# A change to a kernel

A Trainium2 kernel in raw Bass. Each change is traced through the code before it is run; then its result is given, and at the end why.

## The inputs

From the reference program:

~~~python
D_MODEL = 1024
BATCH = 1
SEQ = 256
DEPTH = 2
HEAD_DIM = 64
H_A = 4
H_B = 4
H_C = 8
D_MIX = (H_A + H_B + H_C) * HEAD_DIM
IDX_HEADS = 8
IDX_DIM = 64
TOPK_MAX = 256
DILATIONS = ((128, 1), (512, 4), (2048, 16))
Q_BLOCK = 128
D_FF = 2816
N_MOD = 9
IN_COLS = 3 * D_MIX + IDX_HEADS * IDX_DIM + IDX_DIM + IDX_HEADS
EPS = 1e-6
kernel_name = 'hybrid_dsa_stickbreak_dilated_macaron_adaln'
_drawn_inputs = setup_inputs
def setup_inputs(seed: int = 0) -> dict:
    key = jax.random.key(seed)
    ks = jax.random.split(key, 24)
    f32 = jnp.float32
    L, D = DEPTH, D_MODEL
    def nrm(k, shape, scale):
        return jax.random.normal(k, shape, f32) * scale
    def gain(k, shape):
        return 1.0 + 0.05 * jax.random.normal(k, shape, f32)
    return {
        'x': nrm(ks[0], (BATCH, SEQ, D), 1.0),
        'c': nrm(ks[1], (BATCH, D), 1.0),
        'w_ada': nrm(ks[2], (L, D, N_MOD * D), 0.5 * D ** -0.5),
        'b_ada': nrm(ks[3], (L, N_MOD * D), 0.02),
        'norm_ffn1': gain(ks[4], (L, D)),
        'w_gate1': nrm(ks[5], (L, D, D_FF), D ** -0.5),
        'w_up1': nrm(ks[6], (L, D, D_FF), D ** -0.5),
        'w_down1': nrm(ks[7], (L, D_FF, D), D_FF ** -0.5),
        'norm_mix': gain(ks[8], (L, D)),
        'w_in': nrm(ks[9], (L, D, IN_COLS), D ** -0.5),
        'qn_a': gain(ks[10], (L, HEAD_DIM)),
        'kn_a': gain(ks[11], (L, HEAD_DIM)),
        'qn_c': gain(ks[12], (L, HEAD_DIM)),
        'kn_c': gain(ks[13], (L, HEAD_DIM)),
        'g_out': gain(ks[14], (L, D_MIX)),
        'w_out': nrm(ks[15], (L, D_MIX, D), D_MIX ** -0.5),
        'norm_ffn2': gain(ks[16], (L, D)),
        'w_gate2': nrm(ks[17], (L, D, D_FF), D ** -0.5),
        'w_up2': nrm(ks[18], (L, D, D_FF), D ** -0.5),
        'w_down2': nrm(ks[19], (L, D_FF, D), D_FF ** -0.5),
    }
def setup_inputs(seed=0):
    import zlib
    import numpy as np
    out = dict(_drawn_inputs(seed))
    spreads = {}
    factors = {'norm_ffn1': 3.479,
     'qn_a': 6.543,
     'kn_a': 7.548,
     'qn_c': 5.5,
     'kn_c': 6.939,
     'norm_ffn2': 4.286}
    for name, (base, spread) in spreads.items():
        noise = np.random.default_rng([zlib.crc32(name.encode()), seed]).standard_normal(out[name].shape)
        drawn = base * np.exp(spread * noise) if base else spread * noise
        out[name] = jnp.asarray(drawn.astype(out[name].dtype))
    for name, factor in factors.items():
        out[name] = (out[name] * factor).astype(out[name].dtype)
    return out
~~~

## The kernel

This version passes the check below. Parts that the changes do not touch are left out, as marked.

~~~python
from contextlib import ExitStack
import numpy as np
import concourse.bass as bass
from concourse import mybir
F32 = mybir.dt.float32
F32R = mybir.dt.float32r
BF16 = mybir.dt.bfloat16
I32 = mybir.dt.int32
ALU = mybir.AluOpType
ACT = mybir.ActivationFunctionType
AX_X = mybir.AxisListType.X
P = 128
HD = 64
H_A, H_B, H_C, H_I = 4, 4, 8, 8
DILATIONS = ((128, 1), (512, 4), (2048, 16))
EPS = 1e-6
NEG = -1e30
TAKEN = -3e38
CW = 256
NSLOT = 3
N_MOD = 9
GRP = 4
# ... lines 23 to 26 left out
def build(nc, x, c, w_ada, b_ada, norm_ffn1, w_gate1, w_up1, w_down1, norm_mix, w_in, qn_a, kn_a, qn_c, kn_c,
          g_out, w_out, norm_ffn2, w_gate2, w_up2, w_down2, out):
    _, S, D = x.shape
    L = w_in.shape[0]
    FF = w_gate1.shape[2]
    KT = D // P
    TT = S // P
    NF = FF // CW
    FT = FF // P
    HALF = 512
    TOPK = min(256, S // 4)
# ... lines 38 to 45 stand in the diff
    OUT_CHUNKS = [(0, 1), (1, 1), (2, 1), (3, 1), (4, 2), (6, 2)]
    U_FFN = (0, NF + NC // NSLOT + len(OUT_CHUNKS) // NSLOT)
    U_IN = NF
    U_OUT = NF + NC // NSLOT
    U_LAYER = U_FFN[1] + NF
    ADA_L = N_MOD * D // CW
    AHEAD = 2 * D // CW
    MID = ADA_L - 3 * NF
    CT = CW // P
# ... lines 55 to 60 left out
    v_in, v_out, v_ada = map(wide, (w_in, w_out, w_ada))
# ... lines 62 to 64 left out
    with ctx:
        def sb(name, shape, dt=F32):
            return ctx.enter_context(nc.sbuf_tensor(name, shape, dt))
        def sem(name):
            return ctx.enter_context(nc.semaphore(name))
# ... lines 70 to 72 left out
        ada = sb("ada", [P, 2, KT, CW])
# ... lines 74 to 76 left out
        hhi = sb("hhi", [P, KT, S], F32R)
# ... lines 78 to 84 stand in the diff
        vs = sb("vs", [P, TT, D])
# ... lines 86 to 92 stand in the diff
        ones = sb("ones", [P, P])
        heads1 = sb("heads1", [P, P])
# ... lines 95 to 97 left out
        pT = sb("pT", [P, TT, GRP, P])
        eb = sb("eb", [P, GRP * (S + P)])
        guhi = sb("guhi", [P, 2 * S], F32R)
# ... lines 101 to 107 stand in the diff
        colL = sb("colL", [P, KT, 13])
        qkg = sb("qkg", [P, L, 4])
        qkgL = sb("qkgL", [P, 4])
# ... lines 111 to 113 left out
        var = sb("var", [P, TT, 4])
# ... lines 115 to 130 stand in the diff
        z0 = zf[:, 0:GRP * S].rearrange("p (h s) -> p h s", h=GRP)
# ... lines 132 to 140 left out
        distf = xn[:, 0, 0:S]
        ge0 = xn[:, 0, S:2 * S]
        tmpf = xn[:, 0, 2 * S:3 * S]
        maskC = xn[:, 0, 3 * S:4 * S]
        PS = [ctx.enter_context(nc.psum_tensor(f"bank{i}", [P, HALF], F32)) for i in range(8)]
        DB = PS[0:4]
        GB, UB0, UB1, SB_ = PS[4], PS[5], PS[6], PS[7]
        PROJ = [PS[0], PS[1], PS[7]]
        EVEN, ODD, SSB, TRB, PVB = PS[3], PS[4], PS[2], PS[5], PS[6]
        raw_full = [sem(f"raw_full{k}") for k in range(NSLOT)]
        hi_full = [sem(f"hi_full{k}") for k in range(NSLOT)]
        split_done = [sem(f"split_done{k}") for k in range(NSLOT)]
        ada_full = [sem(f"ada_full{k}") for k in range(2)]
        ada_used = [sem(f"ada_used{k}") for k in range(2)]
        acc_ready = sem("acc_ready")
        modc_done = sem("modc_done")
# ... lines 157 to 176 left out
        gate_ready = sem("gate_ready")
# ... lines 178 to 186 left out
        proj_act = sem("proj_act")
        proj_dve = sem("proj_dve")
        sq_ready = sem("sq_ready")
        ssq_done = sem("ssq_done")
        rqk_ready = sem("rqk_ready")
        pair_done = sem("pair_done")
        rel_read = sem("rel_read")
        rel_used = sem("rel_used")
# ... lines 195 to 201 stand in the diff
        o_read = sem("o_read")
        ln_ready = sem("ln_ready")
        log1m_ready = sem("log1m_ready")
        cum_done = sem("cum_done")
# ... lines 206 to 222 stand in the diff
            return P * (int(job[-1]) + 1)
        def logits_of(job):
            return LG[SOFT.index(job) % 2][:, 0:GRP * width(job)].rearrange("p (h s) -> p h s", h=GRP)
        def chunk_cols(w, n=CW):
            return w[:, :].rearrange("p (k n) -> p k n", k=8)[:, :, 0:n]
        def at_cols(start, n):
# ... lines 229 to 234 stand in the diff
            return ADA_PRE + l * ADA_TURNS[slot] + n
        MODC_PRE = AHEAD // 2
        MODC_L = NF + 1 + NF
        ACC_L = NF + MID + NF
        NB = 3
# ... lines 240 to 242 left out
        def _(sp):
# ... lines 244 to 252 left out
            def fill(slot, use, dst, src, waited=False):
                if not waited:
                    sp.wait_ge(split_done[slot], use + 1)
                sp.dma_start(dst, src).then_inc(raw_full[slot], 16)
            def ffn(l, base, wg, wu, wd):
                with sp.Fori(0, NF) as i:
                    use, k0, f0, r0 = (sp.snap(v) for v in (turn(l, base) + i, l * KT, i * CW, l * FT + i * 2))
# ... lines 260 to 276 stand in the diff
                ffn(l, U_FFN[1], v_gate2, v_up2, v_down2)
            for t in range(TT):
                sp.wait_ge(x_ready, NB * TT * L + t + 1)
                sp.dma_start(out_v[:, t, :], xs[:, t, :]).then_inc(x_out, 16)
            sp.wait_ge(x_out, 16 * TT)
# ... lines 282 to 305 left out
        def _(act):
# ... lines 307 to 326 left out
            def copy_gate(l, n):
                act.wait_ge(gate_done, nth(l, NB, n + 1))
                for half in range(2):
                    act.activation(gate[:, half * HALF:(half + 1) * HALF], GATES[n][half][:, :], ACT.Copy,
                                   scale=1.0 if n == 1 else 0.5).then_inc(gate_ready, 1)
# ... lines 332 to 359 left out
            def evacuate(l, n):
                kind, part = CHUNKS[n]
# ... lines 362 to 372 stand in the diff
                    act.activation(kiT[:, :], bank[:, 0:S], ACT.Copy)
# ... lines 374 to 376 left out
                else:
                    off = {"va": 0, "vb": H_A * HD, "vc": (H_A + H_B) * HD}[kind] + part * CW
                    last = act.activation(vs[:, :, off:off + CW], both, ACT.Copy)
                last.then_inc(proj_act, 1)
            def inv_rms(l, n):
                j = NORMED.index(n)
# ... lines 383 to 391 stand in the diff
                    act.wait_ge(rel_used, nth(l, 3, j - 1))
                for odd in range(2):
                    last = act.activation(LG[j % 2][:, odd * HALF:(odd + 1) * HALF], (EVEN, ODD)[odd][:, :], ACT.Relu)
                last.then_inc(rel_read, 1)
            def exps(l, job):
                j = SOFT.index(job)
# ... lines 398 to 408 stand in the diff
            def softplus_log(l, st):
                z, e = ((z0, e0), (z1, e1))[st]
                act.wait_ge(pair_read, nth(l, 8, PAIR_READS.index(f"Z{st}") + 1))
                act.activation(e, z, ACT.Abs)
                act.drain()
                act.activation(e, e, ACT.Exp, scale=-1.0)
                act.drain()
                act.activation(e, e, ACT.Ln, bias=1.0).then_inc(ln_ready, 1)
            def stick_exps(l):
                for j in range(3):
                    act.wait_ge(zc_ready, nth(l, 3, j + 1))
                    part = z1 if j == 2 else z0[:, 2 * j:2 * j + 2, :]
                    act.activation(part, part, ACT.Exp).then_inc(a_ready, 1)
            act.wait_ge(tables, 2)
            act.wait_ge(x_in, 16)
# ... lines 424 to 429 stand in the diff
                copy_gate(l, 0)
# ... lines 431 to 434 left out
                for n in range(NC + 1):
# ... lines 436 to 439 left out
                    if n + 2 < NC:
# ... lines 441 to 467 stand in the diff
                        last = act.activation(eb[:, a:b], xn[:, t, a:b], ACT.Square, accum_out=ss[:, t, g:g + 1])
# ... lines 469 to 471 left out
                for n in range(NSLOT, len(OUT_CHUNKS)):
                    k = n % NSLOT
                    nk = OUT_CHUNKS[n][1]
# ... lines 475 to 480 stand in the diff
                copy_gate(l, 2)
        @block.vector
        def _(dve):
            for k in range(NSLOT):
                dve.sem_inc(split_done[k], 1)
# ... lines 486 to 501 left out
            dve.drain()
# ... lines 503 to 505 left out
            dve.tensor_scalar(maskC, dm16, 0.0, None, ALU.is_equal)
# ... lines 507 to 517 stand in the diff
                dve.scalar_tensor_tensor(aliA[:, h, :], distf, -s_a[h], causal[:, :], ALU.mult, ALU.add)
# ... lines 519 to 523 left out
# ... lines 524 to 538 stand in the diff
                for slot in slots:
                    dve.drain().then_inc(ada_used[slot], 1)
            def read_modc(done, dst, bank):
                dve.wait_ge(modc_done, done)
                dve.tensor_copy(dst, bank)
            def diagonal(n):
                off = (3 * n + 2) * KT
                dve.drain()
                dve.tensor_tensor(modc[:, off:off + KT], modc[:, off:off + KT], biasL[:, 3 * n + 2, :], ALU.add)
                dve.drain()
                for k in range(KT):
                    last = dve.tensor_scalar(gate[:, k * P:(k + 1) * P], ident[:, :], modc[:, off + k:off + k + 1], None, ALU.mult)
                last.then_inc(diag_ready, 1)
# ... lines 552 to 649 left out
            def head_norm(l, n):
# ... lines 651 to 689 stand in the diff
                w = width(job)
                lg = logits_of(job)
                even, odd = in_pair(job)
                bias = aliA if job[0] == "A" else aliC[:, GRP * int(job[1]):GRP * (int(job[1]) + 1), :]
                dve.wait_ge(pair_done, nth(l, len(PAIRS), PAIRS.index(job) + 1))
# ... lines 695 to 699 left out
                last.then_inc(pair_read, 1)
                dve.drain()
                if job[0] == "A":
# ... lines 703 to 738 stand in the diff
                dve.wait_ge(pair_done, nth(l, len(PAIRS), PAIRS.index(f"Z{st}") + 1))
                for odd_, bank in enumerate((EVEN, ODD)):
                    last = dve.scalar_tensor_tensor(z[:, odd_::2, :], bank[:, 0:2 * w].rearrange("p (h s) -> p h s", h=2), HD ** -0.5,
                                                    strictT[:, 0:w].unsqueeze(1).to_broadcast([P, 2, w]), ALU.mult, ALU.add)
                last.then_inc(pair_read, 1)
            def softplus(l, st):
                z, e = ((z0, e0), (z1, e1))[st]
                dve.wait_ge(ln_ready, nth(l, 2, st + 1))
                dve.scalar_tensor_tensor(e, z, 0.0, e, ALU.max, ALU.add).then_inc(log1m_ready, 1)
            def minus_cum(l):
                for j in range(3):
                    part = z1 if j == 2 else z0[:, 2 * j:2 * j + 2, :]
                    dve.wait_ge(cum_done, nth(l, 3, j + 1))
                    dve.tensor_tensor(part, part, CUM[j][:, :].rearrange("p (h s) -> p h s", h=4 if j == 2 else 2), ALU.subtract).then_inc(zc_ready, 1)
# ... lines 753 to 757 left out
            with dve.Fori(0, L) as l:
# ... lines 759 to 771 left out
                for n in range(NC + 1):
                    if n >= 2 and n - 2 in NORMED:
# ... lines 774 to 824 stand in the diff
                        last = dve.tensor_scalar(xn[:, t, a:b], xn[:, t, a:b], rstd[:, t, g:g + 1], None, ALU.mult)
                    last.then_inc(xn_ready, 1)
                transposed(l, 3, colL[:, :, 12], None)
                for n in range(NSLOT, len(OUT_CHUNKS)):
# ... lines 829 to 834 stand in the diff
                    split_lo(k, turn(l, U_FFN[1]))
# ... lines 836 to 838 left out
        def _(pe):
# ... lines 840 to 850 left out
            def sum_ada(ready, slots, bank, at_=0):
                pe.wait_ge(acc_ready, ready)
                for slot in slots:
                    for j in range(CT):
                        last = pe.matmul(bank[:, at_:at_ + 1], acc[:, slot, j * P:(j + 1) * P], ones[:, 0:1], start=True, stop=True)
                        at_ += 1
                return last
            def spread_gate(l, n):
                pe.wait_ge(diag_ready, nth(l, NB, n + 1))
                for half in range(2):
                    last = pe.matmul(GATES[n][half][:, :], ones[:, :], gate[:, half * HALF:(half + 1) * HALF], start=True, stop=True)
                last.then_inc(gate_done, 1)
# ... lines 863 to 909 left out
            def project(l, n):
                kind, part = CHUNKS[n]
                slot = n % NSLOT
                bank = PROJ[n % 3]
                pe.wait_ge(split_done[slot], turn(l, U_IN + n // NSLOT) + 2)
                if n >= 3:
# ... lines 916 to 922 stand in the diff
# ... lines 923 to 937 left out
            def sum_squares(l, n):
                j = NORMED.index(n)
# ... lines 940 to 961 stand in the diff
# ... lines 962 to 964 left out
            def relevance(l, j):
                if j == 0:
                    pe.wait_ge(proj_act, nth(l, NC - len(NORMED), 3))
# ... lines 968 to 972 left out
            def attend(l, job):
# ... lines 974 to 1015 stand in the diff
                    for h in range(GRP):
                        last = pe.transpose(TRB[:, h * P:(h + 1) * P], lg[:, h, b * P:(b + 1) * P], ident[:, :])
# ... lines 1018 to 1024 stand in the diff
                    probs = lambda b, h: z1[:, h, :] if b == 1 else z0[:, h, t * P:(t + 1) * P]
                else:
# ... lines 1027 to 1032 stand in the diff
                    for b in range(t + 1):
                        last = pe.matmul(PVB[:, h * HD:(h + 1) * HD], probs(b, h), vs[:, b, off + h * HD:off + (h + 1) * HD],
                                         start=(b == 0), stop=(b == t))
                last.then_inc(pv_done, 1)
            for n in range(AHEAD // 2):
                sum_ada(n + 1, [0, 1], SB_).then_inc(modc_done, 1)
            with pe.Fori(0, L) as l:
                turn_h(l, 0)
                ffn(l, 0)
                pe.wait_ge(gate_ready, nth(l, 2 * NB, 2))
                turn_h(l, 1)
# ... lines 1044 to 1087 stand in the diff
                    for k in range(nk):
                        kt = k0 + k
                        for t in range(TT):
                            tok = slice(t * P, (t + 1) * P)
                            for half in range(2):
                                w = slice(k * D + half * HALF, k * D + (half + 1) * HALF)
# ... lines 1094 to 1099 stand in the diff
        'qn_c', 'kn_c', 'g_out', 'w_out', 'norm_ffn2', 'w_gate2', 'w_up2', 'w_down2']
# ... lines 1101 to 1116 left out
~~~

## The check

Each version is built for the chip and then run in the instruction-level simulator with its race detector on. The run must end, and the outputs must be finite and agree with the reference within bounds. A version can fail by a data race, a semaphore race, a deadlock, NaN or inf, wrong values, a read of memory that it has not written, or a refusal by the build. The simulator fills memory that was never written with NaN and refuses most reads of bytes that still belong to an earlier tile.

## Change 1, to the kernel above

~~~diff
--- before.py
+++ after.py
@@ -38,8 +38,8 @@
     assert D == 1024 and S == 256 and FF % CW == 0 and TT == 2 and TOPK % 8 == 0
     sizes = [H_A * HD] * 3 + [H_I * HD, HD, H_I] + [H_B * HD] * 3 + [H_C * HD] * 3
     at = dict(zip(("qa", "ka", "va", "qi", "ki", "wi", "qb", "kb", "vb", "qc", "kc", "vc"), np.cumsum([0] + sizes[:-1]).tolist()))
-    CHUNKS = [("qi", 0), ("qi", 1), ("ki", 0), ("ka", 0), ("qa", 0), ("va", 0), ("kb", 0), ("qb", 0), ("vb", 0),
-              ("kc", 0), ("kc", 1), ("qc", 0), ("qc", 1), ("vc", 0), ("vc", 1)]
+    CHUNKS = [("qi", 0), ("qi", 1), ("ki", 0), ("kc", 0), ("qc", 0), ("vc", 0), ("kb", 0), ("qb", 0),
+              ("kc", 1), ("qc", 1), ("ka", 0), ("qa", 0), ("vb", 0), ("vc", 1), ("va", 0)]
     NC = len(CHUNKS)
     NORMED = [n for n, (k, _) in enumerate(CHUNKS) if k in ("ka", "qa", "kc", "qc")]
     GAIN = {"qa": 0, "ka": 1, "qc": 2, "kc": 3}
@@ -78,7 +78,11 @@
         hlo = sb("hlo", [P, KT, S], F32R)
         gate = sb("gate", [P, D])
         qk1 = sb("qk1", [P, 4, S])
-        qk2 = sb("qk2", [P, 4, S])
+        qcT = sb("qcT", [P, 4, S])
+        kcT = sb("kcT", [P, 4, S])
+        sqr = sb("sqr", [P, 2, S])
+        rqk = sb("rqk", [P, 2, S])
+        selb = sb("selb", [P, TT, S])
         qbT = sb("qbT", [P, 2, S])
         kbT = sb("kbT", [P, 2, S])
         kiT = sb("kiT", [P, S])
@@ -86,7 +90,6 @@
         wi = sb("wi", [P, TT, H_I])
         aliA = sb("aliA", [P, H_A, S])
         aliC = sb("aliC", [P, H_C, S])
-        mult = sb("mult", [P, S], BF16)
         causal = sb("causal", [P, S])
         strictT = sb("strictT", [P, S], BF16)
         ident = sb("ident", [P, P])
@@ -101,7 +104,7 @@
         gulo = sb("gulo", [P, 2 * S], F32R)
         top8 = sb("top8", [P, 8])
         cT = sb("cT", [P, KT])
-        acc = sb("acc", [P, 2, CW])
+        acc = sb("acc", [P, MID, CW])
         modc = sb("modc", [P, (N_MOD + 2) * KT])
         biasL = sb("biasL", [P, N_MOD, KT])
         cols = sb("cols", [P, L, KT, 13])
@@ -115,16 +118,12 @@
         rs = sb("rs", [P, TT, 4])
         tn = sb("tn", [P, TT, 4])
         rstd = sb("rstd", [P, TT, 4])
-        mx = sb("mx", [P, 2, GRP])
-        sm = sb("sm", [P, 2, GRP])
-        rsm = sb("rsm", [P, 2, GRP])
+        mx = sb("mx", [P, 6, GRP])
+        sm = sb("sm", [P, 6, GRP])
+        rsm = sb("rsm", [P, 6, GRP])
         eps = sb("eps", [P, 1])
         rows = vs[0:N_MOD + 4, :, :]
-        sqr = vs[:, :, D - 2 * S:D - S]
-        rqk = vs[:, :, D - S:D]
-        ptf = pT[:, :, :, :].rearrange("p b h t -> p (b h t)")
-        score = ptf[:, 0:S]
-        selb = ptf[:, S:S + TT * S].rearrange("p (t s) -> p t s", t=TT)
+        score = acc
         silu = eb[:, 0:2 * S]
         guf = eb[:, 2 * S:4 * S]
         zf = hTf[:, :, :].rearrange("p k s -> p (k s)")
@@ -195,7 +194,6 @@
         pair_read = sem("pair_read")
         logits_ready = sem("logits_ready")
         exps_ready = sem("exps_ready")
-        probs_ready = sem("probs_ready")
         tr_done = sem("tr_done")
         pT_ready = sem("pT_ready")
         pv_done = sem("pv_done")
@@ -206,17 +204,15 @@
         zc_ready = sem("zc_ready")
         a_ready = sem("a_ready")
         block = ctx.enter_context(nc.Block())
-        PAIRS = ["rel0", "rel1", "rel2", "A0", "A1", "Z0", "Z1", "C00", "C01", "C10", "C11"]
-        SOFT = ["A0", "A1", "C00", "C01", "C10", "C11"]
-        CJOBS = [s for s in SOFT if s[0] == "C"]
+        PAIRS = ["rel0", "rel1", "rel2", "C00", "C01", "Z0", "Z1", "C10", "C11", "A0", "A1"]
+        SOFT = ["C00", "C01", "C10", "C11", "A0", "A1"]
         TRS = [(s, b) for s in SOFT for b in range(int(s[-1]) + 1)]
-        PVS = ["A0", "A1", "B0", "B1", "C00", "C01", "C10", "C11"]
-        LATE = ("C01", "C11")
-        PV_ORDER = ["A0", "A1", "B0", "B1", "C00", "C01", "C10", "C11"]
+        PVS = ["C00", "C01", "C10", "C11", "B0", "B1", "A0", "A1"]
         PAIR_READS = PAIRS[3:]
         TPB = ((PS[4], PS[5]), (PS[6], PS[0]))
         GATES = ((PS[4], PS[5]), (PS[7], PS[2]), (PS[4], PS[5]))
-        CUM = (PS[2], PS[5], PS[7])
+        CUM = (PS[2], PS[5], PS[6])
+        LATE = ("A1",)
         def in_pair(job):
             return (PS[0], PS[1]) if job in LATE else (EVEN, ODD)
         def width(job):
@@ -229,6 +225,8 @@
             return slice(start, start + n) if isinstance(start, int) else bass.ds(start, n)
         def turn(l, n):
             return l * U_LAYER + n
+        def copied(n):
+            return sum(m not in NORMED for m in range(n + 1))
         def nth(l, per_layer, n):
             return l * per_layer + n
         def ada_turn(l, slot, n):
@@ -260,17 +258,18 @@
                     fill(0, use, chunk_cols(raw[0]), wg[:, bass.ds(k0, KT), bass.ds(f0, CW)])
                     fill(1, use, chunk_cols(raw[1]), wu[:, bass.ds(k0, KT), bass.ds(f0, CW)])
                     fill(2, use, raw[2][:, :].rearrange("p (k n) -> p k n", k=2), wd[:, bass.ds(r0, 2), :])
+            QA = CHUNKS.index(("qa", 0))
             with sp.Fori(0, L) as l:
                 ffn(l, U_FFN[0], v_gate, v_up, v_down)
                 k_in = sp.snap(l * KT)
                 for n, (kind, part) in enumerate(CHUNKS):
                     w = HD + H_I if kind == "ki" else CW
                     col = at[kind] + part * CW
-                    if n == NSLOT:
-                        for slot in range(2):
-                            sp.wait_ge(split_done[slot], turn(l, U_IN + 1) + 1)
+                    if n == QA - 1:
+                        for m in (QA - 1, QA):
+                            sp.wait_ge(split_done[m % NSLOT], turn(l, U_IN + m // NSLOT) + 1)
                     fill(n % NSLOT, turn(l, U_IN + n // NSLOT), chunk_cols(raw[n % NSLOT], w),
-                         v_in[:, bass.ds(k_in, KT), col:col + w], waited=n in (NSLOT, NSLOT + 1))
+                         v_in[:, bass.ds(k_in, KT), col:col + w], waited=n in (QA - 1, QA))
                 for n, (k0, nk) in enumerate(OUT_CHUNKS):
                     fill(n % NSLOT, turn(l, U_OUT + n // NSLOT),
                          raw[n % NSLOT][:, 0:nk * D].rearrange("p (k n) -> p k n", k=nk), v_out[:, bass.ds(l * KT + k0, nk), :])
@@ -362,11 +361,9 @@
                 bank = PROJ[n % 3]
                 act.wait_ge(proj_done, nth(l, NC, n + 1))
                 if n in NORMED:
-                    act.activation(sqr, bank[:, :].rearrange("p (a s) -> p a s", a=2), ACT.Square).then_inc(sq_ready, 1)
+                    act.activation(sqr[:, :, :], bank[:, :].rearrange("p (a s) -> p a s", a=2), ACT.Square).then_inc(sq_ready, 1)
                     return
                 both = bank[:, :].rearrange("p (a s) -> p a s", a=2)
-                if n == NC - 1:
-                    act.wait_ge(proj_dve, nth(l, len(NORMED), len(NORMED)))
                 if kind == "qi":
                     last = act.activation(qk1[:, 2 * part:2 * part + 2, :], both, ACT.Copy)
                 elif kind == "ki":
@@ -383,9 +380,9 @@
                 act.wait_ge(ssq_done, nth(l, len(NORMED), j + 1))
                 if j >= 1:
                     act.wait_ge(proj_dve, nth(l, len(NORMED), j))
-                act.activation(rqk, SSB[:, :].rearrange("p (a s) -> p a s", a=2), ACT.Ln, scale=1.0 / HD, bias=eps[:, :])
+                act.activation(rqk[:, :, :], SSB[:, :].rearrange("p (a s) -> p a s", a=2), ACT.Ln, scale=1.0 / HD, bias=eps[:, :])
                 act.drain()
-                act.activation(rqk, rqk, ACT.Exp, scale=-0.5).then_inc(rqk_ready, 1)
+                act.activation(rqk[:, :, :], rqk[:, :, :], ACT.Exp, scale=-0.5).then_inc(rqk_ready, 1)
             def rel_relu(l, j):
                 act.wait_ge(pair_done, nth(l, len(PAIRS), j + 1))
                 if j >= 2:
@@ -398,11 +395,10 @@
                 act.wait_ge(logits_ready, nth(l, len(SOFT), j + 1))
                 lg = logits_of(job)
                 for h in range(GRP):
-                    last = act.activation(lg[:, h, :], lg[:, h, :], ACT.Exp, bias=mx[:, j % 2, h:h + 1],
-                                          **({"accum_out": sm[:, j % 2, h:h + 1]} if job[0] == "A" else {}))
+                    last = act.activation(lg[:, h, :], lg[:, h, :], ACT.Exp, bias=mx[:, j, h:h + 1], accum_out=sm[:, j, h:h + 1])
                 last.then_inc(exps_ready, 1)
-            def copy_pT(l, job):
-                for b in range(int(job[-1]) + 1):
+            def copy_pT(l, job, *blocks):
+                for b in blocks:
                     n = TRS.index((job, b))
                     act.wait_ge(tr_done, nth(l, len(TRS), n + 1))
                     act.activation(pT[:, b, :, :], TRB[:, :].rearrange("p (h t) -> p h t", h=GRP), ACT.Copy).then_inc(pT_ready, 1)
@@ -424,6 +420,7 @@
             with act.Fori(0, L) as l:
                 act.preload_act_table_set("natural_log_exp_and_others")
                 boundary(l, 0, nth(l, NB * TT, 0))
+                act.preload_act_table(ACT.Silu)
                 for k in range(2):
                     split_hi(k, turn(l, U_FFN[0]))
                 ffn(l, 0)
@@ -441,27 +438,33 @@
                         mix_split(l, n + 2)
                     if n in (4, 5, 6):
                         rel_relu(l, n - 4)
+                    if n == 1:
+                        copy_gate(l, 1)
+                    if n == 8:
+                        exps(l, "C00")
                     if n == 9:
-                        exps(l, "A0")
+                        exps(l, "C01")
                     if n == 10:
-                        exps(l, "A1")
-                    if n in (11, 12):
-                        softplus_log(l, n - 11)
+                        copy_pT(l, "C00", 0)
+                        softplus_log(l, 0)
+                    if n == 11:
+                        copy_pT(l, "C01", 0)
+                        softplus_log(l, 1)
                     if n == 12:
-                        copy_pT(l, "A0")
-                stick_exps(l)
-                exps(l, "C00")
-                copy_pT(l, "A1")
-                exps(l, "C01")
-                copy_pT(l, "C00")
-                exps(l, "C10")
-                copy_pT(l, "C01")
-                exps(l, "C11")
+                        copy_pT(l, "C01", 1)
+                    if n == 13:
+                        exps(l, "C10")
+                    if n == 14:
+                        exps(l, "C11")
+                        stick_exps(l)
+                exps(l, "A0")
+                copy_pT(l, "C10", 0)
                 for k in range(NSLOT):
                     split_hi(k, turn(l, U_OUT), [(whi[k][:, 0:D], raw[k][:, 0:D])])
-                copy_pT(l, "C10")
-                copy_pT(l, "C11")
-                copy_gate(l, 1)
+                copy_pT(l, "C11", 0, 1)
+                exps(l, "A1")
+                copy_pT(l, "A0", 0)
+                copy_pT(l, "A1", 0, 1)
                 for t in range(TT):
                     act.wait_ge(o_read, nth(l, len(PVS), len(PVS) - 1 + t))
                     for g, (a, b) in enumerate(((0, 256), (256, 512), (512, 1024))):
@@ -475,6 +478,7 @@
                     act.wait_ge(out_done, nth(l, len(OUT_CHUNKS), n - NSLOT + 1))
                     split_hi(k, turn(l, U_OUT + 1), [(whi[k][:, 0:nk * D], raw[k][:, 0:nk * D])])
                 boundary(l, 2, nth(l, NB * TT, 2 * TT))
+                act.preload_act_table(ACT.Silu)
                 for k in range(2):
                     split_hi(k, turn(l, U_FFN[1]))
                 ffn(l, 1)
@@ -507,11 +511,16 @@
             dve.drain()
             dve.tensor_tensor(tmpf, tmpf, maskC, ALU.add)
             dve.drain()
-            dve.scalar_tensor_tensor(mult[:, :], distf, float(DILATIONS[0][0]), tmpf, ALU.is_le, ALU.add)
+            dve.scalar_tensor_tensor(tmpf, distf, float(DILATIONS[0][0]), tmpf, ALU.is_le, ALU.add)
             dve.drain()
-            dve.tensor_tensor(mult[:, :], mult[:, :], ge0, ALU.mult)
+            dve.tensor_tensor(tmpf, tmpf, ge0, ALU.mult)
             dve.drain()
-            dve.tensor_scalar(maskC, mult[:, :], 0.0, NEG, ALU.is_equal, ALU.mult)
+            dve.tensor_scalar(maskC, tmpf, 0.0, NEG, ALU.is_equal, ALU.mult)
+            for m in (2, 3):
+                dve.drain()
+                dve.tensor_scalar(ge0, tmpf, float(m), float(np.log(m)), ALU.is_equal, ALU.mult)
+                dve.drain()
+                dve.tensor_tensor(maskC, maskC, ge0, ALU.add)
             dve.drain()
             s_a, s_c = slopes()
             for h in range(H_A):
@@ -524,15 +533,17 @@
             dve.sem_inc(x_ready, TT)
             dve.wait_ge(gains_in, 8 * 16)
             dve.drain().then_inc(tables, 1)
-            def weigh_ada(turns, slots):
+            def weigh_ada(turns, slots, to=None):
                 for slot, n in zip(slots, turns):
                     dve.wait_ge(ada_full[slot], n * 16)
                 a, b = slots[0], slots[-1] + 1
+                to = slots[0] if to is None else to
+                sums = acc[:, to:to + b - a, :]
                 for k in range(KT):
                     if k == 0:
-                        dve.tensor_scalar(acc[:, a:b, :], ada[:, a:b, k, :], cT[:, 0:1], None, ALU.mult)
+                        dve.tensor_scalar(sums, ada[:, a:b, k, :], cT[:, 0:1], None, ALU.mult)
                     else:
-                        last = dve.scalar_tensor_tensor(acc[:, a:b, :], ada[:, a:b, k, :], cT[:, k:k + 1], acc[:, a:b, :], ALU.mult, ALU.add)
+                        last = dve.scalar_tensor_tensor(sums, ada[:, a:b, k, :], cT[:, k:k + 1], sums, ALU.mult, ALU.add)
                     if k < KT - 1:
                         dve.drain()
                 last.then_inc(acc_ready, 1)
@@ -651,39 +662,40 @@
                 kind, part = CHUNKS[n]
                 j = NORMED.index(n)
                 dve.wait_ge(rqk_ready, nth(l, len(NORMED), j + 1))
-                dst = {"qa": qk2[:, 0:2, :], "ka": qk2[:, 2:4, :], "qc": qk2[:, 2 * part:2 * part + 2, :],
-                       "kc": qk1[:, 2 * part:2 * part + 2, :]}[kind]
+                dst = {"qa": qk1[:, 0:2, :], "ka": qk1[:, 2:4, :], "qc": qcT[:, 2 * part:2 * part + 2, :],
+                       "kc": kcT[:, 2 * part:2 * part + 2, :]}[kind]
                 both = lambda a: a.rearrange("p (a s) -> p a s", a=2)
-                dve.scalar_tensor_tensor(dst, both(PROJ[n % 3][:, :]), qkgL[:, GAIN[kind]:GAIN[kind] + 1], rqk,
+                dve.scalar_tensor_tensor(dst, both(PROJ[n % 3][:, :]), qkgL[:, GAIN[kind]:GAIN[kind] + 1], rqk[:, :, :],
                                          ALU.mult, ALU.mult).then_inc(proj_dve, 1)
             def weigh(l, j):
                 dve.wait_ge(rel_read, nth(l, 3, j + 1))
                 t = 0 if j == 0 else 1
                 w = P * (t + 1)
                 n_heads = 8 if j == 0 else 4
+                sc = score[:, t, 0:w]
                 for h in range(n_heads):
                     head = h + (4 if j == 2 else 0)
                     src = LG[j % 2][:, (h % 2) * HALF + (h // 2) * w:(h % 2) * HALF + (h // 2 + 1) * w]
                     if head == 0:
-                        last = dve.tensor_scalar(score[:, 0:w], src, wi[:, t, 0:1], None, ALU.mult)
+                        last = dve.tensor_scalar(sc, src, wi[:, t, 0:1], None, ALU.mult)
                     else:
-                        last = dve.scalar_tensor_tensor(score[:, 0:w], src, wi[:, t, head:head + 1], score[:, 0:w], ALU.mult, ALU.add)
+                        last = dve.scalar_tensor_tensor(sc, src, wi[:, t, head:head + 1], sc, ALU.mult, ALU.add)
                     if h == n_heads - 1:
                         last.then_inc(rel_used, 1)
                     dve.drain()
                 if j != 1:
-                    dve.scalar_tensor_tensor(score[:, 0:w], score[:, 0:w], HD ** -0.5 * H_I ** -0.5, causal[:, S - w:S], ALU.mult, ALU.add)
+                    dve.scalar_tensor_tensor(sc, sc, HD ** -0.5 * H_I ** -0.5, causal[:, S - w:S], ALU.mult, ALU.add)
                     dve.drain()
             def take_top(t, rounds):
-                w = P * (t + 1)
+                sc = score[:, t, 0:P * (t + 1)]
                 for _ in range(rounds):
-                    dve.max(top8[:, :], score[:, 0:w])
+                    dve.max(top8[:, :], sc)
                     dve.drain()
-                    dve.match_replace(score[:, 0:w], top8[:, :], score[:, 0:w], TAKEN)
+                    dve.match_replace(sc, top8[:, :], sc, TAKEN)
                     dve.drain()
             def select(t):
                 w = P * (t + 1)
-                dve.tensor_scalar(selb[:, t, 0:w], score[:, 0:w], TAKEN, NEG, ALU.not_equal, ALU.mult)
+                dve.tensor_scalar(selb[:, t, 0:w], score[:, t, 0:w], TAKEN, NEG, ALU.not_equal, ALU.mult)
                 dve.drain()
             def logits(l, job):
                 j = SOFT.index(job)
@@ -703,36 +715,25 @@
                     t = int(job[-1])
                     dve.tensor_tensor(lg, lg, selb[:, t:t + 1, 0:w].to_broadcast([P, GRP, w]), ALU.add)
                     dve.drain()
-                dve.tensor_reduce(mx[:, j % 2, :], lg, AX_X, ALU.max)
-                dve.drain()
-                dve.tensor_scalar(mx[:, j % 2, :], mx[:, j % 2, :], -1.0, None, ALU.mult).then_inc(logits_ready, 1)
-            def weigh_probs(l, job):
-                j = SOFT.index(job)
-                w = width(job)
-                lg = logits_of(job)
-                dve.wait_ge(exps_ready, nth(l, len(SOFT), j + 1))
-                for h in range(GRP):
-                    last = dve.scalar_tensor_tensor(lg[:, h, :], lg[:, h, :], 1.0, mult[:, S - w:S], ALU.mult, ALU.mult,
-                                                    accum_out=sm[:, j % 2, h:h + 1])
-                last.then_inc(probs_ready, 1)
-                dve.drain()
+                dve.tensor_reduce(mx[:, j, :], lg, AX_X, ALU.max)
+                dve.drain()
+                dve.tensor_scalar(mx[:, j, :], mx[:, j, :], -1.0, None, ALU.mult).then_inc(logits_ready, 1)
             def read_out(l, job):
                 t = int(job[-1])
                 off = {"A": 0, "B": H_A * HD}.get(job[0], (H_A + H_B) * HD + (int(job[1]) * GRP * HD if job[0] == "C" else 0))
                 if job[0] != "B":
                     j = SOFT.index(job)
-                    if job[0] == "A":
-                        dve.wait_ge(exps_ready, nth(l, len(SOFT), j + 1))
-                    dve.reciprocal(rsm[:, j % 2, :], sm[:, j % 2, :])
+                    dve.wait_ge(exps_ready, nth(l, len(SOFT), j + 1))
+                    dve.reciprocal(rsm[:, j, :], sm[:, j, :])
                     dve.drain()
-                dve.wait_ge(pv_done, nth(l, len(PVS), PV_ORDER.index(job) + 1))
+                dve.wait_ge(pv_done, nth(l, len(PVS), PVS.index(job) + 1))
                 dst = xn[:, t, off:off + GRP * HD]
                 src = PVB[:, 0:GRP * HD]
                 if job[0] == "B":
                     dve.tensor_copy(dst, src).then_inc(o_read, 1)
                 else:
                     dve.tensor_tensor(dst.rearrange("p (h d) -> p h d", h=GRP), src.rearrange("p (h d) -> p h d", h=GRP),
-                                      rsm[:, j % 2, :].unsqueeze(2).to_broadcast([P, GRP, HD]), ALU.mult).then_inc(o_read, 1)
+                                      rsm[:, j, :].unsqueeze(2).to_broadcast([P, GRP, HD]), ALU.mult).then_inc(o_read, 1)
             def stick_logits(l, st):
                 z = (z0, z1)[st]
                 w = S - st * P
@@ -774,51 +775,52 @@
                         head_norm(l, n - 2)
                     if n + 2 < NC:
                         mix_split(l, n + 2)
-                    if n < MID:
-                        slot = n % 2
-                        weigh_ada([ada_turn(l, slot, NF + n // 2 + 1)], [slot])
-                        if n == MID - 1:
-                            off = (AHEAD + 2 * NF) * CT
-                            read_modc(MODC_PRE + nth(l, MODC_L, NF + 1), modc[:, off:off + MID * CT], PVB[:, 0:MID * CT])
-                            diagonal(1)
+                    if n == 0:
+                        diagonal(1)
                     if n == 4:
                         weigh(l, 0)
-                        take_top(0, TOPK // 8)
-                        select(0)
+                        take_top(0, TOPK // 16)
                     if n == 5:
                         weigh(l, 1)
+                        take_top(0, TOPK // 16)
+                        select(0)
                     if n == 6:
                         weigh(l, 2)
-                        take_top(1, TOPK // 16)
+                        take_top(1, TOPK // 64)
                     if n == 7:
-                        take_top(1, TOPK // 16)
+                        logits(l, "C00")
+                        take_top(1, TOPK // 32)
+                    if n == 8:
+                        logits(l, "C01")
+                    if n == 9:
+                        stick_logits(l, 0)
+                        take_top(1, TOPK // 32)
+                    if n == 10:
+                        stick_logits(l, 1)
+                        take_top(1, TOPK // 64)
+                    if n == 11:
+                        read_out(l, "C00")
+                        softplus(l, 0)
+                        take_top(1, TOPK // 32)
                         select(1)
-                    if n in (8, 9):
-                        logits(l, f"A{n - 8}")
-                    if n in (10, 11):
-                        stick_logits(l, n - 10)
-                    if n in (12, 13):
-                        softplus(l, n - 12)
+                    if n == 12:
+                        softplus(l, 1)
+                        logits(l, "C10")
                     if n == 13:
-                        read_out(l, "A0")
-                minus_cum(l)
-                logits(l, "C00")
-                read_out(l, "A1")
-                logits(l, "C01")
-                weigh_probs(l, "C00")
+                        read_out(l, "C01")
+                        logits(l, "C11")
+                    if n == 14:
+                        minus_cum(l)
+                        logits(l, "A0")
+                read_out(l, "C10")
+                logits(l, "A1")
+                read_out(l, "C11")
                 read_out(l, "B0")
                 read_out(l, "B1")
-                read_out(l, "C00")
-                logits(l, "C10")
-                weigh_probs(l, "C01")
-                read_out(l, "C01")
-                logits(l, "C11")
-                weigh_probs(l, "C10")
-                read_out(l, "C10")
-                weigh_probs(l, "C11")
-                read_out(l, "C11")
+                read_out(l, "A0")
                 for k in range(NSLOT):
                     split_lo(k, turn(l, U_OUT), [(wlo[k][:, 0:D], raw[k][:, 0:D], whi[k][:, 0:D])])
+                read_out(l, "A1")
                 for t in range(TT):
                     refine(l, 3, t, 3, [H_A * HD, H_B * HD, H_C * HD])
                     for g, (a, b) in enumerate(((0, 256), (256, 512), (512, 1024))):
@@ -829,6 +831,10 @@
                     k = n % NSLOT
                     nk = OUT_CHUNKS[n][1]
                     split_lo(k, turn(l, U_OUT + 1), [(wlo[k][:, 0:nk * D], raw[k][:, 0:nk * D], whi[k][:, 0:nk * D])])
+                    m = n - NSLOT
+                    weigh_ada([ada_turn(l, m % 2, NF + m // 2 + 1)], [m % 2], m)
+                off = (AHEAD + 2 * NF) * CT
+                read_modc(MODC_PRE + nth(l, MODC_L, NF + 1), modc[:, off:off + MID * CT], PVB[:, 0:MID * CT])
                 residual(l, 1)
                 boundary(l, 2)
                 for k in range(2):
@@ -916,7 +922,9 @@
                     if n - 3 in NORMED:
                         pe.wait_ge(proj_dve, nth(l, len(NORMED), NORMED.index(n - 3) + 1))
                     else:
-                        pe.wait_ge(proj_act, nth(l, NC - len(NORMED), n - 3 - sum(m < n - 3 for m in NORMED) + 1))
+                        pe.wait_ge(proj_act, nth(l, NC - len(NORMED), copied(n - 3)))
+                elif n == 2:
+                    pe.wait_ge(gate_ready, nth(l, 2 * NB, 4))
                 wh, wl = chunk_cols(whi[slot]), chunk_cols(wlo[slot])
                 if kind[0] == "v":
                     for t in range(TT):
@@ -940,22 +948,16 @@
                 pe.wait_ge(sq_ready, nth(l, len(NORMED), j + 1))
                 if j >= 1:
                     pe.wait_ge(rqk_ready, nth(l, len(NORMED), j))
-                pe.matmul(SSB[:, :].rearrange("p (a s) -> p a s", a=2), heads1[:, :], sqr, start=True, stop=True).then_inc(ssq_done, 1)
+                pe.matmul(SSB[:, :].rearrange("p (a s) -> p a s", a=2), heads1[:, :], sqr[:, :, :], start=True, stop=True).then_inc(ssq_done, 1)
             def pair(l, job, products):
                 j = PAIRS.index(job)
                 if job in LATE:
-                    if job == "C01":
-                        pe.wait_ge(proj_dve, nth(l, len(NORMED), len(NORMED)))
-                        pe.wait_ge(proj_act, nth(l, NC - len(NORMED), NC - len(NORMED) - 1))
+                    pe.wait_ge(proj_act, nth(l, NC - len(NORMED), copied(NC - 2)))
+                elif j >= 1:
+                    if PAIRS[j - 1][:3] == "rel":
+                        pe.wait_ge(rel_read, nth(l, 3, j))
                     else:
-                        pe.wait_ge(pair_read, nth(l, 8, PAIR_READS.index("C01") + 1))
-                elif j >= 1:
-                    before = PAIRS[j - 2] if job == "C10" else PAIRS[j - 1]
-                    if before[:3] == "rel":
-                        pe.wait_ge(rel_read, nth(l, 3, PAIRS.index(before) + 1))
-                    else:
-                        pe.wait_ge(pair_read, nth(l, 8, PAIR_READS.index(before) + 1))
-                w = products[0][3]
+                        pe.wait_ge(pair_read, nth(l, 8, PAIR_READS.index(PAIRS[j - 1]) + 1))
                 for n, (head, lhsT, rhs, w) in enumerate(products):
                     bank = in_pair(job)[head % 2]
                     last = pe.matmul(bank[:, (n // 2) * w:(n // 2 + 1) * w], lhsT, rhs, start=True, stop=True)
@@ -974,42 +976,37 @@
                 t = int(job[-1])
                 tok = slice(t * P, (t + 1) * P)
                 w = width(job)
-                if job == "A0":
-                    pe.wait_ge(proj_dve, nth(l, len(NORMED), 2))
-                if job == "C00":
-                    pe.wait_ge(proj_dve, nth(l, len(NORMED), len(NORMED)))
+                if t == 0:
+                    pe.wait_ge(proj_dve, nth(l, len(NORMED), {"C00": 2, "C10": 4, "A0": 6}[job]))
                 if job[0] == "A":
-                    q, k = qk2[:, 0:2, :], qk2[:, 2:4, :]
+                    q, k = qk1[:, 0:2, :], qk1[:, 2:4, :]
                 else:
                     g = int(job[1])
-                    q, k = qk2[:, 2 * g:2 * g + 2, :], qk1[:, 2 * g:2 * g + 2, :]
+                    q, k = qcT[:, 2 * g:2 * g + 2, :], kcT[:, 2 * g:2 * g + 2, :]
                 pair(l, job, [(h, q[head_rows(h), h // 2, tok], k[head_rows(h), h // 2, 0:w], w) for h in range(GRP)])
             def stick(l, st):
                 if st == 0:
-                    pe.wait_ge(proj_act, nth(l, NC - len(NORMED), 6))
+                    pe.wait_ge(proj_act, nth(l, NC - len(NORMED), copied(7)))
                 pair(l, f"Z{st}", [(h, kbT[head_rows(h), h // 2, st * P:(st + 1) * P], qbT[head_rows(h), h // 2, st * P:S], S - st * P)
                                    for h in range(GRP)])
             def cumulate(l):
                 pe.wait_ge(log1m_ready, nth(l, 2, 2))
                 pe.wait_ge(rqk_ready, nth(l, len(NORMED), len(NORMED)))
-                pe.wait_ge(pT_ready, nth(l, len(TRS), 1))
-                pe.wait_ge(proj_act, nth(l, NC - len(NORMED), NC - len(NORMED)))
+                pe.wait_ge(pT_ready, nth(l, len(TRS), TRS.index(("C01", 1)) + 1))
+                pe.wait_ge(o_read, nth(l, len(PVS), PVS.index("C01") + 1))
                 for j in range(2):
                     hs = slice(2 * j, 2 * j + 2)
                     both = CUM[j][:, :].rearrange("p (h s) -> p h s", h=2)
                     pe.matmul(both, upper[:, :], e0[:, hs, :], start=True, stop=False)
                     pe.matmul(both[:, :, P:S], ones[:, :], e1[:, hs, :], start=False, stop=True).then_inc(cum_done, 1)
                 pe.matmul(CUM[2][:, :].rearrange("p (h s) -> p h s", h=4), upper[:, :], e1, start=True, stop=True).then_inc(cum_done, 1)
-            def turn_probs(l, job):
+            def turn_probs(l, job, *blocks):
                 j = SOFT.index(job)
                 lg = logits_of(job)
-                if job[0] == "A":
-                    pe.wait_ge(exps_ready, nth(l, len(SOFT), j + 1))
-                else:
-                    pe.wait_ge(probs_ready, nth(l, len(CJOBS), CJOBS.index(job) + 1))
-                if job == "A1":
+                pe.wait_ge(exps_ready, nth(l, len(SOFT), j + 1))
+                if job == "C10":
                     pe.wait_ge(zc_ready, nth(l, 3, 2))
-                for b in range(int(job[-1]) + 1):
+                for b in blocks:
                     n = TRS.index((job, b))
                     if n >= 1:
                         pe.wait_ge(pT_ready, nth(l, len(TRS), n))
@@ -1018,7 +1015,7 @@
                     last.then_inc(tr_done, 1)
             def values(l, job):
                 t = int(job[-1])
-                n = PV_ORDER.index(job)
+                n = PVS.index(job)
                 if job[0] == "B":
                     pe.wait_ge(a_ready, nth(l, 3, 3))
                     off = H_A * HD
@@ -1027,6 +1024,8 @@
                     pe.wait_ge(pT_ready, nth(l, len(TRS), TRS.index((job, t)) + 1))
                     off = 0 if job[0] == "A" else (H_A + H_B) * HD + int(job[1]) * GRP * HD
                     probs = lambda b, h: pT[:, b, h, :]
+                if job == "C10":
+                    pe.wait_ge(zc_ready, nth(l, 3, 3))
                 if n >= 1:
                     pe.wait_ge(o_read, nth(l, len(PVS), n))
                 for h in range(GRP):
@@ -1044,44 +1043,43 @@
                 wait_h(l, 1)
                 for n in range(NC):
                     project(l, n)
-                    if n < MID:
-                        last = sum_ada(nth(l, ACC_L, AHEAD // 2 + NF + n + 1), [n % 2], PVB, n * CT)
-                        if n == MID - 1:
-                            last.then_inc(modc_done, 1)
+                    if n == 0:
+                        spread_gate(l, 1)
                     if n in (3, 4, 5):
                         relevance(l, n - 3)
                     if n - 1 in NORMED:
                         sum_squares(l, n - 1)
-                    if n in (7, 8):
-                        attend(l, f"A{n - 7}")
-                    if n in (9, 10):
-                        stick(l, n - 9)
+                    if n in (6, 7):
+                        attend(l, f"C0{n - 6}")
+                    if n in (8, 9):
+                        stick(l, n - 8)
+                    if n == 9:
+                        turn_probs(l, "C00", 0)
+                    if n == 10:
+                        values(l, "C00")
+                        turn_probs(l, "C01", 0)
                     if n == 11:
-                        turn_probs(l, "A0")
+                        attend(l, "C10")
+                        turn_probs(l, "C01", 1)
                     if n == 12:
-                        values(l, "A0")
-                cumulate(l)
-                attend(l, "C00")
-                turn_probs(l, "A1")
-                values(l, "A1")
-                attend(l, "C01")
+                        values(l, "C01")
+                        attend(l, "C11")
+                    if n == 13:
+                        attend(l, "A0")
+                        cumulate(l)
+                attend(l, "A1")
+                turn_probs(l, "C10", 0)
+                values(l, "C10")
+                turn_probs(l, "C11", 0, 1)
+                values(l, "C11")
                 values(l, "B0")
                 values(l, "B1")
-                turn_probs(l, "C00")
-                values(l, "C00")
-                attend(l, "C10")
-                turn_probs(l, "C01")
-                values(l, "C01")
-                attend(l, "C11")
-                turn_probs(l, "C10")
-                values(l, "C10")
-                turn_probs(l, "C11")
-                values(l, "C11")
-                pe.wait_ge(zc_ready, nth(l, 3, 3))
-                spread_gate(l, 1)
+                turn_probs(l, "A0", 0)
+                values(l, "A0")
+                turn_probs(l, "A1", 0, 1)
+                values(l, "A1")
                 turn_h(l, 3)
                 wait_h(l, 3)
-                pe.wait_ge(gate_ready, nth(l, 2 * NB, 4))
                 for n, (k0, nk) in enumerate(OUT_CHUNKS):
                     slot = n % NSLOT
                     pe.wait_ge(split_done[slot], turn(l, U_OUT + n // NSLOT) + 2)
@@ -1094,6 +1092,9 @@
                                 last = three(DB[2 * t + half][:, :], hhi[:, kt, tok], hlo[:, kt, tok], whi[slot][:, w], wlo[slot][:, w],
                                              kt == 0, kt == KT - 1)
                     last.then_inc(out_done, 1)
+                for n in range(MID):
+                    last = sum_ada(nth(l, ACC_L, AHEAD // 2 + NF + n + 1), [n], PVB, n * CT)
+                last.then_inc(modc_done, 1)
                 turn_h(l, 2)
                 ffn(l, 1)
 _INS = ['x', 'c', 'w_ada', 'b_ada', 'norm_ffn1', 'w_gate1', 'w_up1', 'w_down1', 'norm_mix', 'w_in', 'qn_a', 'kn_a',
~~~

### Trace

1. Hunks in order.
- CHUNKS is reordered.
- SBUF: `qk2` becomes `qcT` and `kcT`. `sqr`, `rqk` and `selb` get their own space, `mult` goes, and `acc` grows to MID rows. `mx`, `sm` and `rsm` get 6 rows, and `score = acc`.
- Semaphore `probs_ready` goes. PAIRS, SOFT and PVS are reordered, CUM[2] becomes PS[6], LATE becomes A1, and `copied` is added.
- SP: the paired wait moves to chunks QA-1 and QA.
- ACT: `sqr`/`rqk` views, the last `proj_dve` wait removed, `exps` with sums for all jobs, split `copy_pT`, Silu preloads, new schedule.
- DVE: log multiplicities in `maskC`, `weigh_ada(to)`, `head_norm` targets, `score[:, t]`, new schedule, ada work moved to the output chunks.
- PE: project, pair, attend and cumulate waits, new schedule, gate 1 spread at n=0, `sum_ada` after the output matmuls.

2. Indices. The chunks are 0 qi0, 1 qi1, 2 ki, 3 kc0, 4 qc0, 5 vc0, 6 kb, 7 qb, 8 kc1, 9 qc1, 10 ka, 11 qa, 12 vb, 13 vc1, 14 va. NORMED = [3,4,8,9,10,11], so nine are copied. `copied(7)` = 6 and `copied(13)` = 8. NF = 11, ADA_L = 36, MID = 3 and AHEAD = 8.

3. SP. QA = 11. At n=10 the waits are `split_done[1]` and `split_done[2]` at turn U_IN+3 plus 1, exactly what `fill` would use. Chunk 8, the last user of slot 2, is split without needing chunk 10, so there is no cycle.

4. Mask constants. `tmpf` holds counts 0 to 3. `maskC` gets NEG for 0, then ln 2 or ln 3 through `ge0`, with a drain before each dependent read. exp(l + ln m) equals m·exp(l), so dropping `weigh_probs` keeps numerator and sum. Whether left-out lines 519 to 523 still want the old `ge0` is not visible.

5. Selection. TOPK = 64. For t=0 the rounds are 4+4 = 8. For t=1 they are 1+2+2+1+2 = 8. Each gives 64 entries, and the selects precede the A logits at n=14 and later. `score[:, t]` rows are 256 wide and t ≤ 1, inside three rows.

6. `acc` reuse. PE reads of it in the first FFN should be covered by the DVE's `read_modc`. Scores end at n=11, and ada sums are written at output chunks 3, 4, 5 to rows 0, 1, 2. `sum_ada` reads `[n]` at counts l·25 + 16, 17, 18, which is the unchanged increment order. Its bank PS6 is free, since `wait_h(l, 3)` passed before. `read_modc` precedes `boundary(l, 2)`, so the next `turn_h` does not overwrite it. Modc columns 60 to 65 are first printed as needed there; `diagonal(1)` reads 40 to 47, made by the first FFN (columns 16 to 59).

7. Gate 1. `spread_gate` writes PS7 and PS2 at n=0. The first new users are project(2) on PS7 and `sum_squares(3)` on PS2. Project(2) waits for `gate_ready` l·6+4, met by ACT at n=1. `gate` is overwritten by ACT only after `gate_done`.

8. `qk1`. The qi data are read by relevance at PE n=3 to 5. ka is written after `rqk_ready` 5, which follows a later PE matmul, and MATMULs complete in program order per the Trainium skill's TensorE page. This closes.

9. Banks. A1 uses PS0 and PS1, last projected as chunks 12 and 13, and `copied(NC - 2)` = 8 covers both. `cumulate` uses PS2, PS5 and PS6, guarded by rqk 6, `pT_ready` 3 and `o_read` 2. TRB is reused by C10 after `zc_ready` 2, and PVB by `values` C10 after `zc_ready` 3. All readers are covered against the PSUM collision rule of the skill's PSUM page.

10. Progress (ACT taken to evacuate n-1 and normalise n-2; those lines are left out).
- PE n=6 attend C00 needs `proj_dve` 2, DVE n=6.
- PE n=9 transposes C00 after ACT n=8. PE n=10 values need the copy at ACT n=10, whose inputs exist.
- PE n=11 attend C10 needs `proj_dve` 4 at DVE n=11, fed by PE n=10.
- PE n=12 attend C11 needs logits C10 at DVE n=12.
- PE n=13 attend A0 needs `proj_dve` 6 and logits C11, both DVE n=13.
- After the loop, C10, C11, B0, B1, A0, A1 match on PE and DVE, and ACT copies in TRS order. No cycle appears.

11. `pT` and `vs`. The copy of C01 block 0 follows `tr_done`, which follows the `values` of C00 in PE order. vc0 is evacuated before the first copy, va at ACT n=15 before `exps(l, "A0")`. The removed `proj_dve` wait served only the old alias of `sqr`/`rqk` in `vs`.

12. LG buffers. `logits_of` gives C10 and A0 both LG[0], C11 and A1 both LG[1]. C10 is written after `read_out(C00)` and C11 after `read_out(C01)`: safe. But `logits(l, "A0")` at DVE n=14 precedes `read_out(l, "C10")`, while PE transposes C10 only after `attend(l, "A1")`. Does anything hold the write? `pair_done` for A0 comes at PE n=13, too early. `minus_cum` gives no help. `logits` has five left-out lines, 695 to 699, just before `last.then_inc(pair_read, 1)`. The equivalent loop in `stick_logits` takes three, so two more lines could be a `tr_done` wait. A wait there would not deadlock: the C10 transposes need `exps_ready`, `zc_ready` 2 and attend A1, all independent of logits A0. The same holds for A1 over C11.

13. The six-row `mx`, `sm` and `rsm` fit a schedule that runs logits and exps of A0 ahead of the `read_out` of C10: `sm` would be lost with two rows. That fits a guarded LG, but the printed lines do not prove it. The deciding lines are left out.

14. Output normalisation. ACT waits `o_read` 7 for t=0 and 8 for t=1; A0 is seventh and A1 eighth. `split_lo` moved before `read_out(A1)` touches only weights.

15. Space grows by 4096 + 6144 − 512 + 1024 + 192 = 10944 bytes per partition. Several large buffers are left out, so the total cannot be formed. `preload_act_table(ACT.Silu)` is a call whose form cannot be checked.

16. Weighing. Counts, banks, selection rounds and progress all close. The riskiest access is the A0 logits write into LG[0] ahead of the C10 transposes. Unguarded it would be a data race, met in the first layer; the line count and the widened statistics favour a guard. The space total is a lesser risk. The forecast is a pass, with a data race as the main alternative.

Verdict before the run: it passes the check (chance of passing: 75 in 100).

### Result

The version passed the check.

## Why change 1 passed

A near version failed with a data race:

~~~text
RaceCondition: Single-core race (core 0)
READ(acc) without proper synchronization with prior op WRITE(acc) which is DVE instruction #531, but this READ is only synchronized with DVE instructions through #527.
Prior Instruction I-1970 : DVE TensorScalarPtr out=[dt.float32@acc_set:[[512, 128], [1, 256]]] in=[dt.float32@ada_set+768:[[4096, 128], [1, 256]], dt.float32@cT_set+3:[[8, 128], [1, 1]], dt.float32@acc_set:[[512, 128], [1, 256]]] op0=AluOpType.mult reverse0=False op1=AluOpType.add reverse1=False apply_transpose=False is_tensor_scalar_addr=False is_scalar_tensor_tensor=True is_tensor_tensor_scan=False negate_second_output=False 
[cut]
~~~

From that version to this one:

~~~diff
--- before.py
+++ after.py
@@ -105,5 +105,5 @@
         top8 = sb("top8", [P, 8])
         cT = sb("cT", [P, KT])
-        acc = sb("acc", [P, 2, CW])
+        acc = sb("acc", [P, MID, CW])
         modc = sb("modc", [P, (N_MOD + 2) * KT])
         biasL = sb("biasL", [P, N_MOD, KT])
@@ -534,13 +534,15 @@
             dve.wait_ge(gains_in, 8 * 16)
             dve.drain().then_inc(tables, 1)
-            def weigh_ada(turns, slots):
+            def weigh_ada(turns, slots, to=None):
                 for slot, n in zip(slots, turns):
                     dve.wait_ge(ada_full[slot], n * 16)
                 a, b = slots[0], slots[-1] + 1
+                to = slots[0] if to is None else to
+                sums = acc[:, to:to + b - a, :]
                 for k in range(KT):
                     if k == 0:
-                        dve.tensor_scalar(acc[:, a:b, :], ada[:, a:b, k, :], cT[:, 0:1], None, ALU.mult)
+                        dve.tensor_scalar(sums, ada[:, a:b, k, :], cT[:, 0:1], None, ALU.mult)
                     else:
-                        last = dve.scalar_tensor_tensor(acc[:, a:b, :], ada[:, a:b, k, :], cT[:, k:k + 1], acc[:, a:b, :], ALU.mult, ALU.add)
+                        last = dve.scalar_tensor_tensor(sums, ada[:, a:b, k, :], cT[:, k:k + 1], sums, ALU.mult, ALU.add)
                     if k < KT - 1:
                         dve.drain()
@@ -831,5 +833,5 @@
                     split_lo(k, turn(l, U_OUT + 1), [(wlo[k][:, 0:nk * D], raw[k][:, 0:nk * D], whi[k][:, 0:nk * D])])
                     m = n - NSLOT
-                    weigh_ada([ada_turn(l, m % 2, NF + m // 2 + 1)], [m % 2])
+                    weigh_ada([ada_turn(l, m % 2, NF + m // 2 + 1)], [m % 2], m)
                 off = (AHEAD + 2 * NF) * CT
                 read_modc(MODC_PRE + nth(l, MODC_L, NF + 1), modc[:, off:off + MID * CT], PVB[:, 0:MID * CT])
@@ -1092,5 +1094,5 @@
                     last.then_inc(out_done, 1)
                 for n in range(MID):
-                    last = sum_ada(nth(l, ACC_L, AHEAD // 2 + NF + n + 1), [n % 2], PVB, n * CT)
+                    last = sum_ada(nth(l, ACC_L, AHEAD // 2 + NF + n + 1), [n], PVB, n * CT)
                 last.then_inc(modc_done, 1)
                 turn_h(l, 2)
~~~

The place that could most easily break is `acc`, once the three mid-layer sums move behind the output product. DVE weighs turns m = 0, 1, 2 between output splits. PE calls `sum_ada` only after its whole `OUT_CHUNKS` loop. `acc_ready` tells PE that a sum exists; `weigh_ada` waits on `ada_full` and has no wait for PE's read.

The near version kept two rows, so m = 2 rewrote row 0 while PE's n = 0 read still needed m = 0. In the message the write has `acc_set` offset 0 and `cT_set+3`: row 0, k = 3. It is DVE #531, and the read is ordered only through #527. The message does not name the reader; likely it is PE's n = 0 read, and the write belongs to m = 2.

Here `acc` has `MID` = 3 rows, `to` sends turn m to row m, and PE reads `[n]`. No row is rewritten before `read_modc` waits for `modc_done`, which follows all three sums. The rule, from code and message: a ready count orders a read after a write, never the next write after that read. In the kernel before the change, sums alternated with `project`; what held the third write there lies in left-out lines.

On a chip. No chip run of this version is shown, and a pass in the simulator leaves that open.

The trace in hindsight. The forecast was right. Step 6 decided it: it put the sums in rows 0, 1, 2, matched PE's `[n]` at counts l·25 + 16, 17, 18, and closed on `read_modc`. It did not say that two rows would fail because DVE never waits for PE's read between turns. Step 12 left the A0 logits write over C10's probabilities open on left-out lines, and step 13 supported it by inference from the six-row statistics; the pass says the checker found no race there. Step 15's open space total is settled for the build. Steps 4, 10 and 11 also leaned on unseen lines.

To carry over. When a consumer moves behind a whole loop while its producer stays inside, count the buffer rows live at once and look for a wait that orders each rewrite after the earlier read; a ready semaphore alone does not.
